# RWKV stage: the gate token-shift mix moved to GpSimd, vector work tied behind the inversion steps, and the operation order rearranged

A Trainium2 kernel in Tile, reviewed for correctness before it was run.

## The reference

~~~python
import math
import jax, jax.numpy as jnp
from jax import lax
import numpy as np
D_MODEL = 1024
BATCH = 1
SEQ = 256
DEPTH = 2
N_MIXERS = 2
N_A_LAYERS = (DEPTH + 1) // 2
N_B_LAYERS = DEPTH // 2
N_VRES = max(N_B_LAYERS - 1, 0)
D_FF = 2816
CHUNK = 128
D_SGU = 2 * D_MODEL
SGU_GROUPS = 16
SGU_GROUP_DIM = D_SGU // SGU_GROUPS
RWKV_HEAD = 64
RWKV_HEADS = D_MODEL // RWKV_HEAD
DECAY_LORA = 64
AAA_LORA = 64
MV_LORA = 32
GATE_LORA = 160
GN_EPS = 64e-5
LN_EPS = 1e-5
DN_ALPHA = (2 * DEPTH) ** 0.25
DN_BETA = (8 * DEPTH) ** -0.25
kernel_name = "hybrid_sgu_rwkv7_macaron_deepnorm"
def layer_norm(x, g, b, eps=LN_EPS):
    xf = x.astype(jnp.float32)
    mu = jnp.mean(xf, axis=-1, keepdims=True)
    var = jnp.mean(jnp.square(xf - mu), axis=-1, keepdims=True)
    return ((xf - mu) * lax.rsqrt(var + eps) * g + b).astype(x.dtype)
def swiglu(x, w_in, w_out):
    gate, up = jnp.split(x @ w_in, 2, axis=-1)
    return (jax.nn.silu(gate) * up) @ w_out
def sgu_mixer(x, w_in, b_in, ln_g, ln_b, w_sp, b_sp, w_out):
    bsz, seq, _ = x.shape
    z = jax.nn.gelu(x @ w_in + b_in, approximate=False)
    u, v = jnp.split(z, 2, axis=-1)
    v = layer_norm(v, ln_g, ln_b)
    n_chunks = seq // CHUNK
    v = v.reshape(bsz, n_chunks, CHUNK, SGU_GROUPS, SGU_GROUP_DIM)
    causal = jnp.tril(jnp.ones((CHUNK, CHUNK), dtype=bool))
    w = jnp.where(causal[None], w_sp, 0)
    mixed = jnp.einsum('gts,bcsgd->bctgd', w, v) + b_sp.T[None, None, :, :, None]
    mixed = mixed.reshape(bsz, seq, D_SGU)
    return (u * mixed) @ w_out
def rwkv7_scan(r, decay, k, v, a, b):
    def step(state, inp):
        r_t, w_t, k_t, v_t, a_t, b_t = inp
        sa = jnp.einsum('bhij,bhj->bhi', state, a_t)
        state = (state * w_t[:, :, None, :] + sa[..., None] * b_t[:, :, None, :]
                 + v_t[..., None] * k_t[:, :, None, :])
        y = jnp.einsum('bhij,bhj->bhi', state, r_t)
        return state, y
    s0 = jnp.zeros(r.shape[1:3] + (RWKV_HEAD, RWKV_HEAD), jnp.float32)
    _, y = lax.scan(step, s0, (r, decay, k, v, a, b))
    return y
def rwkv7_mixer(x, v_first, vres, mu, w_rkv, w0, w1, w2, a0, a1, a2,
                g1, g2, k_k, k_a, r_k, gn_g, gn_b, w_o):
    bsz, seq, d = x.shape
    H, N = RWKV_HEADS, RWKV_HEAD
    xx = jnp.pad(x, ((0, 0), (1, 0), (0, 0)))[:, :-1] - x
    x_rkv = x[None] + xx[None] * mu[:3, None, None, :]
    r, k, v = jnp.einsum('nbsd,nde->nbse', x_rkv, w_rkv)
    xw = x + xx * mu[3]
    xa = x + xx * mu[4]
    xg = x + xx * mu[5]
    w = -jax.nn.softplus(-(w0 + jnp.tanh(xw @ w1) @ w2)) - 0.5
    if vres is None:
        v_first = v
    else:
        v0, v1, v2 = vres
        xv = x + xx * mu[2]
        v = v + (v_first - v) * jax.nn.sigmoid(v0 + (xv @ v1) @ v2)
    a = jax.nn.sigmoid(a0 + (xa @ a1) @ a2)
    g = jax.nn.sigmoid(xg @ g1) @ g2
    kk = (k * k_k).reshape(bsz, seq, H, N).astype(jnp.float32)
    kk = kk / jnp.maximum(jnp.linalg.norm(kk, axis=-1, keepdims=True), 1e-12)
    k = k * (1 + (a - 1) * k_a)
    def heads(z):
        return z.reshape(bsz, seq, H, N).astype(jnp.float32)
    def tmaj(z):
        return jnp.moveaxis(z, 1, 0)
    r_h, k_h, v_h, a_h = heads(r), heads(k), heads(v), heads(a)
    decay = jnp.exp(-jnp.exp(heads(w)))
    y = rwkv7_scan(tmaj(r_h), tmaj(decay), tmaj(k_h), tmaj(v_h), tmaj(-kk), tmaj(kk * a_h))
    y = jnp.moveaxis(y, 0, 1)
    mean = jnp.mean(y, axis=-1, keepdims=True)
    var = jnp.mean(jnp.square(y - mean), axis=-1, keepdims=True)
    y = (y - mean) * lax.rsqrt(var + GN_EPS) * gn_g.reshape(H, N) + gn_b.reshape(H, N)
    bonus = jnp.sum(r_h * k_h * r_k, axis=-1, keepdims=True) * v_h
    out = ((y + bonus).reshape(bsz, seq, d).astype(x.dtype) * g) @ w_o
    return out, v_first
def setup_inputs(seed: int = 0) -> dict:
    key = jax.random.key(seed)
    ks = iter(jax.random.split(key, 40))
    f32 = jnp.float32
    def nrm(shape, scale):
        return jax.random.normal(next(ks), shape, f32) * scale
    def unif(shape, lo, hi):
        return jax.random.uniform(next(ks), shape, f32, lo, hi)
    D = D_MODEL
    NA, NB, NV = N_A_LAYERS, N_B_LAYERS, N_VRES
    return {
        "x": nrm((BATCH, SEQ, D), 1.0),
        "ln_g": 1.0 + nrm((DEPTH, 3, D), 0.02),
        "ln_b": nrm((DEPTH, 3, D), 0.02),
        "ffn_w_in": nrm((DEPTH, 2, D, 2 * D_FF), D ** -0.5),
        "ffn_w_out": nrm((DEPTH, 2, D_FF, D), D_FF ** -0.5 * DN_BETA),
        "sgu_w_in": nrm((NA, D, 2 * D_SGU), D ** -0.5),
        "sgu_b_in": nrm((NA, 2 * D_SGU), 0.02),
        "sgu_ln_g": 1.0 + nrm((NA, D_SGU), 0.02),
        "sgu_ln_b": nrm((NA, D_SGU), 0.02),
        "sgu_w_sp": nrm((NA, SGU_GROUPS, CHUNK, CHUNK), CHUNK ** -0.5),
        "sgu_b_sp": 1.0 + nrm((NA, SGU_GROUPS, CHUNK), 0.02),
        "sgu_w_out": nrm((NA, D_SGU, D), D_SGU ** -0.5 * DN_BETA),
        "rwkv_mu": unif((NB, 6, D), 0.0, 1.0),
        "rwkv_w_rkv": nrm((NB, 3, D, D), D ** -0.5),
        "rwkv_w0": unif((NB, D), -6.0, -1.0),
        "rwkv_w1": nrm((NB, D, DECAY_LORA), D ** -0.5),
        "rwkv_w2": nrm((NB, DECAY_LORA, D), 0.1 * DECAY_LORA ** -0.5),
        "rwkv_a0": nrm((NB, D), 0.1),
        "rwkv_a1": nrm((NB, D, AAA_LORA), D ** -0.5),
        "rwkv_a2": nrm((NB, AAA_LORA, D), 0.5 * AAA_LORA ** -0.5),
        "rwkv_v0": nrm((NV, D), 0.1),
        "rwkv_v1": nrm((NV, D, MV_LORA), D ** -0.5),
        "rwkv_v2": nrm((NV, MV_LORA, D), 0.5 * MV_LORA ** -0.5),
        "rwkv_g1": nrm((NB, D, GATE_LORA), D ** -0.5),
        "rwkv_g2": nrm((NB, GATE_LORA, D), GATE_LORA ** -0.5),
        "rwkv_k_k": 0.85 + nrm((NB, D), 0.02),
        "rwkv_k_a": 1.0 + nrm((NB, D), 0.02),
        "rwkv_r_k": nrm((NB, RWKV_HEADS, RWKV_HEAD), 0.1),
        "rwkv_gn_g": 1.0 + nrm((NB, D), 0.02),
        "rwkv_gn_b": nrm((NB, D), 0.02),
        "rwkv_w_o": nrm((NB, D, D), D ** -0.5 * DN_BETA),
    }
def reference(x, ln_g, ln_b, ffn_w_in, ffn_w_out, sgu_w_in, sgu_b_in, sgu_ln_g, sgu_ln_b,
              sgu_w_sp, sgu_b_sp, sgu_w_out, rwkv_mu, rwkv_w_rkv, rwkv_w0, rwkv_w1, rwkv_w2,
              rwkv_a0, rwkv_a1, rwkv_a2, rwkv_v0, rwkv_v1, rwkv_v2, rwkv_g1, rwkv_g2,
              rwkv_k_k, rwkv_k_a, rwkv_r_k, rwkv_gn_g, rwkv_gn_b, rwkv_w_o):
    v_first = None
    for i in range(DEPTH):
        x = layer_norm(DN_ALPHA * x + 0.5 * swiglu(x, ffn_w_in[i, 0], ffn_w_out[i, 0]),
                       ln_g[i, 0], ln_b[i, 0])
        j = i // N_MIXERS
        if i % N_MIXERS == 0:
            mix = sgu_mixer(x, sgu_w_in[j], sgu_b_in[j], sgu_ln_g[j], sgu_ln_b[j],
                            sgu_w_sp[j], sgu_b_sp[j], sgu_w_out[j])
        else:
            vres = None if v_first is None else (rwkv_v0[j - 1], rwkv_v1[j - 1], rwkv_v2[j - 1])
            mix, v_first = rwkv7_mixer(x, v_first, vres, rwkv_mu[j], rwkv_w_rkv[j], rwkv_w0[j],
                                       rwkv_w1[j], rwkv_w2[j], rwkv_a0[j], rwkv_a1[j], rwkv_a2[j],
                                       rwkv_g1[j], rwkv_g2[j], rwkv_k_k[j], rwkv_k_a[j],
                                       rwkv_r_k[j], rwkv_gn_g[j], rwkv_gn_b[j], rwkv_w_o[j])
        x = layer_norm(DN_ALPHA * x + mix, ln_g[i, 1], ln_b[i, 1])
        x = layer_norm(DN_ALPHA * x + 0.5 * swiglu(x, ffn_w_in[i, 1], ffn_w_out[i, 1]),
                       ln_g[i, 2], ln_b[i, 2])
    return x
_first_inputs = setup_inputs
def setup_inputs(seed=0):
    import zlib
    import numpy as np
    out = dict(_first_inputs(seed))
    spreads = {}
    factors = {'sgu_b_in': 7.761,
     'sgu_ln_g': 29.046,
     'sgu_ln_b': 29.849,
     'sgu_b_sp': 8.0,
     'rwkv_w1': 8.0,
     'rwkv_w2': 8.0,
     'rwkv_a0': 7.104,
     'rwkv_k_k': 24.541,
     'rwkv_k_a': 8.0,
     'rwkv_gn_g': 27.253,
     'rwkv_gn_b': 29.537}
    for name, (base, spread) in spreads.items():
        noise = np.random.default_rng([zlib.crc32(name.encode()), seed]).standard_normal(out[name].shape)
        drawn = base * np.exp(spread * noise) if base else spread * noise
        out[name] = __import__('jax').numpy.asarray(drawn.astype(out[name].dtype))
    for name, factor in factors.items():
        out[name] = (out[name] * factor).astype(out[name].dtype)
    return out
_narrow_inputs = setup_inputs
def setup_inputs(seed=0):
    out = dict(_narrow_inputs(seed))
    wider = {'sgu_b_sp': 3.8, 'rwkv_k_k': 4.03, 'rwkv_gn_g': 3.25, 'rwkv_gn_b': 3.17}
    for name, times in wider.items():
        mean = out[name].mean()
        out[name] = (mean + times * (out[name] - mean)).astype(out[name].dtype)
    return out
_drawn_inputs = setup_inputs
def setup_inputs(seed=0):
    import zlib
    import numpy as np
    out = dict(_drawn_inputs(seed))
    spreads = {}
    factors = {}
    for name, (base, spread) in spreads.items():
        noise = np.random.default_rng([zlib.crc32(name.encode()), seed]).standard_normal(out[name].shape)
        drawn = base * np.exp(spread * noise) if base else spread * noise
        out[name] = __import__('jax').numpy.asarray(drawn.astype(out[name].dtype))
    for name, factor in factors.items():
        out[name] = (out[name] * factor).astype(out[name].dtype)
    return out
~~~

## The kernel before

This version passed the check below.

Parts that the change does not touch are left out, as marked.

~~~python
import contextlib
import math
import numpy as np
import concourse.bacc as bacc
import concourse.bass as bass
import concourse.tile as tile
from concourse import mybir
from concourse.bass_utils import run_bass_kernel_spmd
F32 = mybir.dt.float32
F32R = mybir.dt.float32r
AF = mybir.ActivationFunctionType
ALU = mybir.AluOpType
AX = mybir.AxisListType
PSUM = bass.MemoryType.PSUM
DRAM = bass.MemoryType.DRAM
PE = mybir.EngineType.PE
SP = mybir.EngineType.SP
ENG = {PE, SP}
P = 128
D = 1024
DFF = 2816
NB = DFF // 256
DSGU = 2048
ALPHA = 4 ** 0.25
LN_EPS = 1e-5
GN_EPS = 64e-5
KAPPA = math.exp(-0.5)
NH = 16
LOAD_AHEAD = 8
SPLIT_AHEAD = 5
NOSYNC = mybir.DependencyInfo(mybir.DependencyClass.NoSync, mybir.DependencyReason.DATA)
ONCE = {"mu", "muT", "bsp", "bspT", "wc"}
N_RAW, N_W, N_WX, N_S4 = 4, 4, 6, 22
AHEAD = 4
def consts():
# ... lines 36 to 40 left out
    return {
        "c_ident": np.eye(P, dtype=np.float32),
        "c_tri": tri, "c_mask": mask,
        "c_one": np.ones((1, D), np.float32),
        "c_eye32": np.eye(32, dtype=np.float32).reshape(1, 1024),
    }
class Stream:
    def __init__(self, tc, raw, wh, wl):
# ... lines 49 to 52 left out
        self.ring = [None] * (N_W + N_WX)
    def add(self, parts):
        self.units.append(parts)
        return len(self.units) - 1
# ... lines 57 to 65 left out
    def load(self, now, upto=None):
        while len(self.loaded) < (upto or len(self.units)):
# ... lines 68 to 71 left out
            t = self.raw.tile([P, 1024], F32, tag="raw", name=f"raw{v}")
# ... lines 73 to 75 left out
    def advance(self, now, ahead, upto=None):
# ... lines 77 to 80 left out
        while len(self.done) < min(n, self.top + 1 + ahead, len(self.loaded)):
# ... lines 82 to 92 left out
            h = hp.tile([P, 1024], F32R, tag=f"wh{t}", name=f"wh{u}", bufs=1)
            l = lp.tile([P, 1024], F32R, tag=f"wl{t}", name=f"wl{u}", bufs=1)
# ... lines 95 to 102 left out
class Builder:
# ... lines 104 to 116 left out
    def extra(self, kind):
# ... lines 118 to 120 left out
        pool = self.ext.enter_context(self.tc.tile_pool(name="ext" + kind, bufs=1, reuse_waits="tile"))
        self.ws.ext = pool if kind == "w" else None
        self.xpool = pool if kind == "s" else None
    def op(self, fn, *keys):
        self.ops.append((fn, keys, self.ahead))
    def flush(self):
        if self.late:
            self.op(self.late)
        self.late = None
    def after(self, inst, other):
        self.tc.add_manual_dep(inst.ins, other.ins.name, NOSYNC, reason="slot")
    def w(self, key):
        return self.ws.get(self.uid[key])
    def run(self, first):
        for i, (_, keys, _) in enumerate(self.ops):
            for k in keys:
                if k not in self.uid:
                    self.uid[k] = self.ws.add(self.defs[k])
                    if k[0] in self.native:
                        self.ws.native.add(self.uid[k])
                self.ws.last[self.uid[k]] = i
        self.ws.load(-1, 2)
# ... lines 143 to 146 left out
    def s4(self, name, dt=F32, x=False):
        self.n += 1
        if x:
            return self.xpool.tile([P, 1024], dt, tag="s4x", name=f"{name}_{self.n}", bufs=2 * N_WX)
        return self.sp.tile([P, 1024], dt, tag="s4", name=f"{name}_{self.n}")
    def small(self, name, shape, dt=F32, bufs=2):
        return self.sm.tile(shape, dt, tag=name, name=name, bufs=1 if name in ONCE or name[-1] in "01" else bufs)
    def bank(self, pool, tag, name):
        return pool.tile([P, 512], F32, tag=tag, name=name)
# ... lines 156 to 194 left out
    def moments(self, st, eps):
# ... lines 196 to 198 left out
        ve = self.small("ve", [P, 1])
        nc.vector.tensor_scalar(ve, mv[:, 1:2], eps, None, op0=ALU.add)
        return mv, self.rsqrt(ve, 1)
    def affine(self, y, mv, rs, g, b, out):
        nc = self.nc
        nc.vector.scalar_tensor_tensor(y, y, mv[:, 0:1], g, op0=ALU.subtract, op1=ALU.mult)
        nc.vector.scalar_tensor_tensor(out, y, rs, b, op0=ALU.mult, op1=ALU.add)
    def layer_norm(self, acc, x, c, gb, store=None):
        nc = self.nc
        y = self.s4("y")
        st = self.small("st", [P, 2, 6])
        for n in range(2):
            s = slice(n * 512, n * 512 + 512)
            nc.vector.scalar_tensor_tensor(y[:, s], acc[n], c, x[:, s], op0=ALU.mult, op1=ALU.add)
            nc.vector.bn_stats(st[:, n, :], y[:, s])
        mv, rs = self.moments(st, LN_EPS / (ALPHA * ALPHA))
        xn = self.s4("x")
        for n in range(2):
            s = slice(n * 512, n * 512 + 512)
            self.affine(y[:, s], mv, rs, gb[0][:, s], gb[1][:, s], xn[:, s])
            if store is not None:
                nc.sync.dma_start(store[:, s], xn[:, s])
# ... lines 221 to 233 left out
    def def_cols(self, key, src, cols):
        v = src.rearrange("(k p) f -> p k f", p=P)
        w = 512 // len(cols)
        for u in range(4):
            parts = []
            for i, c in enumerate(cols):
                parts.append((
                    lambda t, i=i, w=w: t.rearrange("p (k g f) -> p k g f", k=2, f=w)[:, :, i, :],
                    v[:, 2 * u:2 * u + 2, c:c + w]))
            self.defs[key, u] = parts
    def keys(self, key):
        return [(key, u) for u in range(4)]
    def def_rows(self, key, src):
        self.defs[key] = [(lambda t: t, src)]
    def proj_both(self, key, xs, done, between=None):
        st = {}
# ... lines 250 to 275 left out
    def ffn(self, i, j, S, hooks=(), store=None):
# ... lines 277 to 291 left out
        def done(c):
            def f(m, ps):
# ... lines 294 to 297 left out
                nc.scalar.activation(hb[:, o + 256:o + 512], ps[:, 0:256], AF.Silu)
                nc.vector.tensor_tensor(hb[:, o:o + 256], hb[:, o + 256:o + 512], ps[:, 256:512], op=ALU.mult)
            return f
        def T(c):
# ... lines 302 to 324 left out
        def ln(m):
            def f():
                S["x"][m] = self.layer_norm(st["acc"][m], S["x"][m], 0.5 / ALPHA, st["gb"], store and store[m])
            return f
        def gb():
            st["gb"] = self.load_gb(i, 2 * j)
        xs = lambda: st["xs"]
        if not self.late:
            self.ahead = 0
        self.op(start)
        self.op(cm(0))
        self.ahead = AHEAD
        self.flush()
        self.proj_seq((tag, "i", 0), 0, xs, done(0))
        self.proj_seq((tag, "i", 1), 0, xs, done(1), {1: [cm(1)]})
# ... lines 340 to 342 left out
        for c in range(2, NB):
            if c == 4:
                self.op(gb)
            if hooks and c in (NB - 5, NB - 3):
                self.op(hooks[c == NB - 3])
# ... lines 348 to 354 left out
        L = NB - 1
# ... lines 356 to 365 left out
    def sgu(self, S):
# ... lines 367 to 401 left out
        def vdone(p):
            def f(m, ps):
                h, s = p // 2, slice((p % 2) * 512, (p % 2) * 512 + 512)
                v = st["v"][m][h][:, s]
                nc.vector.tensor_tensor(v, ps, st["bv"][h][:, s], op=ALU.add)
                nc.scalar.activation(v, v, AF.Gelu)
                nc.vector.bn_stats(st["vst"][m][:, p, :], v)
# ... lines 409 to 428 left out
        def udone(p):
            def f(m, ps):
# ... lines 431 to 435 left out
                h, s = p // 2, slice((p % 2) * 512, (p % 2) * 512 + 512)
                nc.vector.tensor_tensor(u, ps, st["bu"][h][:, s], op=ALU.add)
                nc.scalar.activation(u, u, AF.Gelu)
            return f
        def M(p):
            def f():
                for m in range(2):
# ... lines 443 to 448 left out
                    for i in range(4):
# ... lines 450 to 452 left out
                        nc.vector.scalar_tensor_tensor(u, ps[:, s], st["bsp"][:, g:g + 1], u,
                                                       op0=ALU.add, op1=ALU.mult)
            return f
        def T(p):
# ... lines 457 to 476 left out
        def ln(m):
            def f():
                S["x"][m] = self.layer_norm(st["acc"][m], S["x"][m], 1.0 / ALPHA, st["gb"])
            return f
        def gb():
            st["gb"] = self.load_gb(0, 1)
        xs = lambda: st["xs"]
        self.op(start)
        self.op(cm(0))
        self.flush()
        self.proj_seq(("sv", 0), 0, xs, vdone(0))
        self.op(start2)
# ... lines 489 to 509 left out
        self.proj_both(("su", 3), xs, udone(3), {1: [M(2)], 3: [T(2)]})
        self.op(gb)
        self.ahead = 99
        group(1, M(3), T(3))
# ... lines 514 to 528 left out
    def rwkv(self, S):
        nc = self.nc
        a = {k[5:]: v for k, v in self.a.items() if k.startswith("rwkv_")}
        V, G, A = nc.vector, nc.gpsimd, nc.scalar
        mm = nc.tensor.matmul
        rw = lambda n, h, m: ("rw", n, h, m if {(n, 0), (n, 1)} & NATIVE else 0)
        for n in range(3):
            for h in range(2):
                for m in range(2):
                    self.def_cols(rw(n, h, m), a["w_rkv"][0, n], [h * 512])
                    if (n, m) in NATIVE:
                        self.native.add(rw(n, h, m))
        for k in range(8):
            self.def_rows(("rwo", k), a["w_o"][0, k * P:(k + 1) * P, :])
        st = {"xs": {}, "E": {}, "kk": [None, None], "kp": [None, None], "a": [None, None],
              "R": [None, None], "KB": [None] * 4, "KBT": {}, "A": {}, "VU": [None] * 4, "vb": [None, None],
              "sg": [None, None], "Y": {}, "o": {}, "xf": [None, None], "xx": [None, None]}
        def loads():
            mu = st["mu"] = self.small("mu", [48, P])
            nc.sync.dma_start(mu, a["mu"][0].rearrange("n (k p) -> (n k) p", p=P))
            w = st["w1a1"] = self.s4("w1a1")
            w4 = w.rearrange("p (k i e) -> p k i e", k=8, i=2)
# ... lines 551 to 557 left out
        def start():
            mu, w = st["mu"], st["w1a1"]
            w4 = w.rearrange("p (k i e) -> p k i e", k=8, i=2)
            ps = self.tpb()
            nc.tensor.transpose(ps[:, :48], mu, self.ident[:48, :48])
            muT = self.small("muT", [P, 48])
            V.tensor_copy(muT, ps[:, :48])
            wm = self.s4("w1a1m")
            wm4 = wm.rearrange("p (k i e) -> p k i e", k=8, i=2)
            for k in range(8):
                for i in range(2):
                    c = (3 + i) * 8 + k
                    A.activation(wm4[:, k, i, :], w4[:, k, i, :], AF.Copy, scale=muT[:, c:c + 1])
            st["mu"], st["w1a1"] = muT, (w, wm)
        def lora_g():
            st["g1"] = []
# ... lines 574 to 578 left out
        def lora_g2():
            t = self.s4("g2")
            nc.sync.dma_start(t, a["g2"][0, 0:P, :])
            t2 = self.s4("g2b")
            nc.sync.dma_start(t2[:32, :], a["g2"][0, P:160, :])
            st["g2"] = (t, t2)
        def params(*names):
            def f():
                for n in names:
                    src = a[n][0].rearrange("h j -> (h j)") if n == "r_k" else a[n][0]
                    st[n] = self.bcast(src, n)
            return f
        half = lambda q: slice(q * 512, q * 512 + 512)
        def cm(m, q):
            def f():
                if q == 0:
                    st["xf"][m], st["xx"][m] = self.s4("xf"), self.s4("xx")
                xf, xx = st["xf"][m], st["xx"][m]
                self.transpose8(S["x"][m], lambda q, ps: A.copy(xf[:, half(q)], ps), (q,))
                x3 = xf.rearrange("p (k t) -> p k t", k=8)
                d3 = xx.rearrange("p (k t) -> p k t", k=8)
                k = slice(q * 4, q * 4 + 4)
                V.tensor_tensor(d3[:, k, 1:P], x3[:, k, 0:P - 1], x3[:, k, 1:P], op=ALU.subtract)
                if m == 0:
                    V.tensor_scalar(d3[:, k, 0:1], x3[:, k, 0:1], -1.0, None, op0=ALU.mult)
                else:
                    p3 = st["xf"][0].rearrange("p (k t) -> p k t", k=8)
                    V.tensor_tensor(d3[:, k, 0:1], p3[:, k, P - 1:P], x3[:, k, 0:1], op=ALU.subtract)
            return f
        def mix(n, m, q, out):
            for k in range(4 * q, 4 * q + 4):
                s = slice(k * P, k * P + P)
                V.scalar_tensor_tensor(out[:, s], st["xx"][m][:, s], st["mu"][:, n * 8 + k:n * 8 + k + 1],
                                       st["xf"][m][:, s], op0=ALU.mult, op1=ALU.add)
        def mix_in(n, m, q):
            def f():
                if q == 0:
                    t = st["mix", n, m] = self.s4("mix", x=True)
                    if n > 2 or (n, m) in NATIVE:
                        st["xs"][n, m] = t
                    else:
                        st["xs"][n, m] = self.s4("mh", F32R, x=True), self.s4("ml", F32R, x=True)
                t, xs = st["mix", n, m], st["xs"][n, m]
                mix(n, m, q, t)
                if isinstance(xs, tuple):
                    self.split(xs[0][:, half(q)], xs[1][:, half(q)], t[:, half(q)])
            return f
        def lora1(m):
            def f():
                ps = self.tpb()
                for i, x in enumerate((st["xf"][m], st["xx"][m])):
                    for k in range(8):
                        s = slice(k * P, k * P + P)
                        mm(ps[:, :P], lhsT=st["w1a1"][i][:, s], rhs=x[:, s], start=i + k == 0, stop=i + k == 8)
                th, ah = self.small(f"th{m}", [65, P]), self.small(f"ah{m}", [65, P])
                V.memset(th[64:65, :], 1.0)
                V.memset(ah[64:65, :], 1.0)
                A.activation(th[:64, :], ps[:64, :P], AF.Tanh)
                A.copy(ah[:64, :], ps[64:128, :P])
                st["th", m], st["ah", m] = th, ah
            return f
        def lora2(m, n, name, th):
            def f():
                if n == 0:
                    st[name, m] = self.s4(name)
                ps = self.accb()
                mm(ps, lhsT=st[th, m], rhs=st[name][:65, half(n)], start=True, stop=True)
                A.activation(st[name, m][:, half(n)], ps, AF.Sigmoid)
            return f
        def decay(m, n):
            def f():
                if n == 0:
                    st["E"][m] = [self.s4(e) for e in ("Ep", "Em", "Ex")]
                Ep, Em, Ex = st["E"][m]
                s = half(n)
                ps = self.accb()
                mm(ps, lhsT=self.tri, rhs=st["w2", m][:, s], start=True, stop=True)
# ... lines 656 to 675 left out
        def kdone(h):
            def f(m, ps):
                if h == 0:
                    st["kk"][m], st["kp"][m] = self.s4("kk"), self.s4("kp")
                s = slice(h * 512, h * 512 + 512)
                V.tensor_tensor(st["kk"][m][:, s], ps, st["k_k"][:, s], op=ALU.mult)
                A.copy(st["kp"][m][:, s], ps)
            return f
        heads = lambda t: t.rearrange("p (h j) -> p h j", j=64)
        per_head = lambda t, n=NH: t.unsqueeze(2).broadcast_to([P, n, 64])
        def kprep(m, h):
            def f():
                s = half(h)
                kk, kp, at = st["kk"][m][:, s], st["kp"][m][:, s], st["a2", m][:, s]
                if h == 0:
# ... lines 691 to 693 left out
                ss = self.small("ss", [P, 8])
                V.tensor_reduce(ss, heads(sq), axis=AX.X, op=ALU.add)
                V.tensor_scalar(ss, ss, 1e-24, None, op0=ALU.max)
                rn = self.rsqrt(ss, 8)
                V.scalar_tensor_tensor(sq, at, -1.0, st["k_a"][:, s], op0=ALU.add, op1=ALU.mult)
                V.scalar_tensor_tensor(kp, sq, 1.0, kp, op0=ALU.add, op1=ALU.mult)
                V.tensor_tensor(heads(kk), heads(kk), per_head(rn, 8), op=ALU.mult)
                V.tensor_tensor(at, at, kk, op=ALU.mult)
            return f
        lo, hi = slice(0, 64), slice(64, 128)
        def zb(m, h):
            def f():
                s = half(h)
                Ep, Em, Ex = st["E"][m]
                st["Z", m], st["B", m] = st["kk"][m], st["a2", m]
                kk, bt = st["Z", m][:, s], st["B", m][:, s]
                V.scalar_tensor_tensor(kk, kk, -1.0, Ex[:, s], op0=ALU.mult, op1=ALU.mult)
                V.tensor_tensor(bt, bt, Em[:, s], op=ALU.mult)
            return f
        def kn(m, h):
            def f():
                st["K", m] = st["E"][m][1]
                k = st["K", m][:, half(h)]
                V.tensor_tensor(k, st["kp"][m][:, half(h)], k, op=ALU.mult)
            return f
        def kb(m):
            def f():
                kn, bn = st["K", m], st["B", m]
                k0 = self.s4("KB")
                st["KB"][2 * m] = k0
                G.dma_start(k0[lo, :], kn[lo, :])
                G.dma_start(k0[hi, :], bn[lo, :])
                if m == 0:
                    k1 = self.s4("KB")
                    st["KB"][1] = k1
                    G.dma_start(k1[hi, :], kn[hi, :])
                    G.dma_start(k1[lo, :], bn[hi, :])
            return f
        def rdone(h):
            def f(m, ps):
                if h == 0:
                    st["R"][m] = (st["E"][m][0], self.small(f"bonus{m}", [P, NH]))
                R, bo = st["R"][m]
                rk = self.s4("rk")[:, 0:512]
                s = slice(h * 512, h * 512 + 512)
                V.tensor_tensor(R[:, s], ps, st["E"][m][0][:, s], op=ALU.mult)
                V.tensor_tensor(rk, ps, st["kp"][m][:, s], op=ALU.mult)
                V.tensor_tensor(rk, rk, st["r_k"][:, s], op=ALU.mult)
                V.tensor_reduce(bo[:, h * 8:h * 8 + 8], heads(rk), axis=AX.X, op=ALU.add)
            return f
        def vdone(h):
            def f(m, ps):
                if h == 0:
                    st["vb"][m] = self.s4("vb")
                A.copy(st["vb"][m][:, h * 512:h * 512 + 512], ps)
            return f
        def vu(m, c):
            def f():
                t = st["VU"][2 * m + c] = self.s4("VU")
                r = slice(c * 64, c * 64 + 64)
                A.copy(t[r, :], st["vb"][m][r, :])
            return f
        def bonus(m, n):
            def f():
                if n == 0:
                    st["v", m], st["vb"][m] = st["vb"][m], self.s4("vb")
                v, vb = st["v", m][:, half(n)], st["vb"][m][:, half(n)]
                V.tensor_tensor(heads(vb), heads(v), per_head(st["R"][m][1][:, n * 8:n * 8 + 8], 8), op=ALU.mult)
                V.tensor_tensor(vb, vb, st["gn_b"][:, half(n)], op=ALU.add)
            return f
        def stash(m):
            def f():
                G.dma_start(self.dX[m], S["x"][m])
            return f
        def unstash(m):
            def f():
                S["x"][m] = self.s4("x")
                nc.sync.dma_start(S["x"][m], self.dX[m])
            return f
        def cm_zr(m, z, q):
            def f():
                if z == 0 and q == 0:
                    st["ZR", m] = [self.s4("ZR", x=True) for q in range(2)]
                src = st["R"][m][0] if z else st["Z", m]
                def evac(q, ps):
                    A.copy(st["ZR", m][q].rearrange("p (b c z t) -> p b c z t", b=4, c=2, z=2)[:, :, :, z, :],
                           ps.rearrange("p (b c t) -> p b c t", b=4, c=2))
                self.transpose8(src, evac, (q,))
            return f
        def cm_kb(m, i, q):
            def f():
                if i == 1 and q == 0:
                    st["KBT", m] = [self.s4("KBT") for q in range(2)]
                def evac(q, ps):
                    t = st["KBT", m][q].rearrange("p (b x) -> p b x", b=4)
                    for c in range(2):
                        o = c * P + 64 * (c ^ i)
                        A.copy(t[:, :, o:o + 64], ps.rearrange("p (b x) -> p b x", b=4)[:, :, c * 64:c * 64 + 64])
                self.transpose8(st["KB"[i], m], evac, (q,))
            return f
        def masked(out, ps, mask):
            n = mask.shape[1]
            V.tensor_tensor(out.rearrange("p (h t) -> p h t", t=n), ps.rearrange("p (h t) -> p h t", t=n),
                            mask.unsqueeze(1).broadcast_to([P, 512 // n, n]), op=ALU.mult)
        def ab(m, c):
            def f():
                if c == 0 and m == 0:
                    st["D"], st["Aof"] = self.s4("D"), self.s4("Aof")
                b0 = (m * 16 + c * 8) * 32
                D, Of = (st[k][:, b0:b0 + 256] for k in ("D", "Aof"))
                ps = self.tpb()
                for pr in range(8):
                    for e in range(2):
                        pp = slice(e * 64, e * 64 + 64)
                        o = (pr % 4) * 256 + c * P
                        ob = o + 64 * (1 - c)
                        mm(ps[pp, pr * 64:pr * 64 + 64], lhsT=st["KBT", m][pr // 4][pp, ob:ob + 64],
                           rhs=st["ZR", m][pr // 4][pp, o:o + 64], start=True, stop=True,
                           tile_position=(e * 64, e * 64))
                p3 = ps.rearrange("p (b t) -> p b t", b=8)
                for out, k in ((Of, 32), (D, 0)):
                    V.tensor_tensor(out.rearrange("p (b t) -> p b t", b=8), p3[:, :, k:k + 32],
                                    self.mask[:, k:k + 32].unsqueeze(1).broadcast_to([P, 8, 32]), op=ALU.mult)
                for e in range(2):
                    r = slice(e * 64 + 32, e * 64 + 64)
                    A.copy(D[r, :], Of[r, :])
            return f
        def scores(m, c, q):
            def f():
                ch = 2 * m + c
                if q == 0:
                    st["A"][ch] = [self.s4("A", x=m == 0) for e in range(2)]
                ps = [self.tpb() for e in range(2)]
                for i in range(4):
                    for e in range(2):
                        pp = slice(e * 64, e * 64 + 64)
                        o = i * 256 + c * P
                        mm(ps[e][:, i * P:i * P + P], lhsT=st["KBT", m][q][pp, o:o + P],
                           rhs=st["ZR", m][q][pp, o:o + P], start=True, stop=True, tile_position=(e * 64, 0))
                for e in range(2):
                    masked(st["A"][ch][e][:, q * 512:q * 512 + 512], ps[e], self.mask)
            return f
        def inv_eye():
            st["H"] = self.s4("H")
            nc.sync.dma_start(st["H"], a_eye.partition_broadcast(P))
        def inv_load():
            st["M"] = self.s4("M")
            V.transpose(st["M"].rearrange("p (s t) -> p t s", s=32), st["D"].rearrange("p (b t) -> p t b", b=32))
        def inv_step(s):
            def f():
                if s == 0:
                    st["T1"] = self.small("T1", [P, 256])
                M3, H3 = (st[k].rearrange("p (s t) -> p s t", s=32) for k in "MH")
                n = 31 - s
                hv, tv = H3[:, 0:s + 1, s + 1:32], st["T1"][:, :(s + 1) * n].rearrange("p (s t) -> p s t", t=n)
                V.tensor_tensor(tv, H3[:, 0:s + 1, s:s + 1].broadcast_to([P, s + 1, n]),
                                M3[:, s:s + 1, s + 1:32].broadcast_to([P, s + 1, n]), op=ALU.mult)
                V.tensor_tensor(hv, hv, tv, op=ALU.add)
            return f
        def inv_zero():
            st["Hf"] = [self.s4("Hf", x=True) for m in range(2)]
            for t in st["Hf"]:
                G.memset(t, 0.0)
        def inv_out():
            H = st["H"]
            st["G"] = self.s4("G")
            V.transpose(st["G"].rearrange("p (b s) -> p s b", b=32), H.rearrange("p (s t) -> p s t", s=32))
            st["Hd"] = self.s4("Hd")
            V.transpose(st["Hd"].rearrange("p (b t) -> p t b", b=32), H.rearrange("p (s t) -> p t s", s=32))
        def inv_fill(m):
            def f():
                for blk in (1, 0):
                    for e in range(2):
                        r = slice(e * 64 + blk * 32, e * 64 + blk * 32 + 32)
                        out = st["Hf"][m].rearrange("p (b t) -> p b t", t=64)[r, :, blk * 32:blk * 32 + 32]
                        src = st["Hd"][r, m * 512:m * 512 + 512].rearrange("p (b t) -> p b t", t=32)
                        (A.copy if e else V.tensor_copy)(out, src)
            return f
        def offdiag(m):
            def f():
                if m == 0:
                    st["Q"] = self.s4("Q")
                Q = st["Q"]
                ps = self.tpb()
                for b in range(16):
                    for e in range(2):
                        r0, q0 = e * 64, e * 64 + 32
# ... lines 881 to 887 left out
        def offdiag2(m):
            def f():
                Q = st["Q"]
# ... lines 891 to 902 left out
            return f
        par = lambda h: slice((h % 2) * 64, (h % 2) * 64 + 64)
        col = lambda h: slice((h // 2) * 64, (h // 2) * 64 + 64)
        class Chunk:
            def __init__(c_, ch):
# ... lines 908 to 919 left out
            def av(c_):
# ... lines 921 to 924 left out
                X = c_.X = self.small("X", [P, 512])
                A.copy(X, ps)
            def x(c_):
                if c_.ch:
                    ps, S0 = self.mmb(), st["S", c_.ch]
                    for h in range(NH):
                        mm(ps[par(h), col(h)], lhsT=c_.zr(h, 0), rhs=S0[par(h), col(h)], start=True, stop=True,
                           tile_position=((h % 2) * 64, (h % 2) * 64))
                    V.tensor_tensor(c_.X, c_.X, ps, op=ALU.add)
            def rs(c_):
                if c_.c == 0:
# ... lines 936 to 951 left out
            def s(c_):
# ... lines 953 to 956 left out
                S1 = st["S", c_.ch + 1] = self.small("S", [P, 512])
                wc = st["wc"][:, c_.ch, :].unsqueeze(2).broadcast_to([P, 8, 64])
                s3, p3 = S1.rearrange("p (b i) -> p b i", b=8), ps.rearrange("p (b i) -> p b i", b=8)
                if c_.ch:
                    V.tensor_tensor(S1, ps, st["S", c_.ch], op=ALU.add)
                    V.tensor_tensor(s3, s3, wc, op=ALU.mult)
                else:
                    V.tensor_tensor(s3, p3, wc, op=ALU.mult)
            def y(c_):
                for h in range(NH):
# ... lines 967 to 985 left out
        def gate(m, n):
            def f():
# ... lines 988 to 991 left out
                ps = self.tpb()
                mm(ps, lhsT=gT[:, 0:P], rhs=st["g2"][0][:, s], start=True, stop=False)
                mm(ps, lhsT=gT[0:32, P:2 * P], rhs=st["g2"][1][:32, s], start=False, stop=True)
                A.copy(st["g", m][:, s], ps)
            return f
        def outn(m, e):
            def f():
                if e == 0:
                    st["yc", m], st["on", m] = self.s4("yc"), self.s4("o")
                pe = lambda t: t.rearrange("p (b e j) -> p b e j", b=8, e=2)[:, :, e, :]
                Y = heads(st["Y"][m][e])
                yn, q = pe(st["yc", m]), pe(st["on", m])
                s1 = self.small("sa", [P, 8])
                V.tensor_reduce(s1, Y, axis=AX.X, op=ALU.add)
                V.tensor_scalar(s1, s1, 1.0 / 64, None, op0=ALU.mult)
                V.tensor_tensor(yn, Y, per_head(s1, 8), op=ALU.subtract)
                A.activation(q, yn, AF.Square)
                s2 = self.small("sb", [P, 8])
                V.tensor_reduce(s2, q, axis=AX.X, op=ALU.add)
                V.tensor_scalar(s2, s2, 1.0 / 64, GN_EPS, op0=ALU.mult, op1=ALU.add)
                rs = self.rsqrt(s2, 8)
                V.tensor_tensor(yn, yn, per_head(rs, 8), op=ALU.mult)
            return f
        def outg(m, n):
            def f():
                s = slice(n * 512, n * 512 + 512)
                yn = st["yc", m][:, s]
                V.tensor_tensor(yn, yn, st["gn_g"][:, s], op=ALU.mult)
                V.tensor_tensor(yn, yn, st["vb"][m][:, s], op=ALU.add)
                V.tensor_tensor(st["on", m][:, s], yn, st["g", m][:, s], op=ALU.mult)
            return f
        def out_cm(m, q):
            def f():
# ... lines 1025 to 1027 left out
                h, l = st["o"][m]
                self.transpose8(st["on", m], lambda q, ps: self.split(h[:, half(q)], l[:, half(q)], ps), (q,))
            return f
        def O(k, m):
# ... lines 1032 to 1039 left out
        def ln(m):
            def f():
                S["x"][m] = self.layer_norm(st["acc", m], S["x"][m], 1.0 / ALPHA, st["gb"])
            return f
        def gb():
            st["gb"] = self.load_gb(1, 1)
        a_eye, a_one = self.a["c_eye32"][0], self.a["c_one"]
        DX, DW = A, nc.sync
        C = [Chunk(ch) for ch in range(4)]
# ... lines 1049 to 1090 left out
        for i in range(31):
            ops[f"i{i}"] = inv_step(i)
        for n in ("k_k", "k_a", "r_k", "gn_b", "gn_g"):
            ops["p:" + n] = params(n)
        ops.update({"iload": inv_load, "ih": inv_eye, "iout": inv_out, "hz": inv_zero, "g1": lora_g, "g2": lora_g2, "gb": gb,
                    "xw": lambda: self.extra("w")})
        def emit(started):
            if not started:
                self.op(loads)
                self.op(start)
            self.ws.shut.append(len(self.ops))
            self.op(lambda: self.extra("s"))
            for t in ORDER.split():
                if t == "flush":
                    self.flush()
                else:
                    self.op(ops[t], *keys.get(t, ()))
            self.late = ops["ln1"]
        return (loads, start), emit
def body(tc, nc, stages, **a):
    with contextlib.ExitStack() as es:
        pool = lambda name, bufs, **k: es.enter_context(tc.tile_pool(name=name, bufs=bufs, **k))
# ... lines 1113 to 1118 left out
        for n in ("ident", "tri", "mask"):
            setattr(b, n, pools["cp"].tile([P, P], F32, name=n))
        b.mhalf = pools["cp"].tile([P, 16], F32, name="mhalf")
        nc.vector.memset(b.mhalf, -0.5)
        dp = pool("dp", 1, space=DRAM)
        b.dW = dp.tile([4, 1024], F32, name="dW")
        b.dX = dp.tile([2, P, 1024], F32, name="dX")
        x = a["x"].rearrange("b (m p) d -> (b m) p d", p=P)
        o = a["out"].rearrange("b (m p) d -> (b m) p d", p=P)
        S = {"x": []}
        es.enter_context(tc.manual_schedule(engines=ENG))
        for m in range(2):
            S["x"].append(b.s4("x"))
        nc.sync.dma_start(S["x"][0][:, 0:512], x[0][:, 0:512])
        nc.sync.dma_start(b.ident, a["c_ident"])
        nc.sync.dma_start(S["x"][0][:, 512:D], x[0][:, 512:D])
        def rest():
            nc.sync.dma_start(S["x"][1], x[1])
            for n in ("tri", "mask"):
                nc.sync.dma_start(getattr(b, n), a["c_" + n])
        if "rwkv" in stages:
            hooks, emit = b.rwkv(S)
        for s, t in zip(stages, stages[1:] + type(stages)([None])):
            if s[0] == "f":
                b.ffn(int(s[1]), int(s[2]), S, hooks if t == "rwkv" else (), None if t else o)
            elif s == "sgu":
                b.sgu(S)
            else:
                emit(s != stages[0])
        b.flush()
        b.extra("w")
        b.run(rest)
        b.ext.close()
ORDER = """
p:k_k cm00 cm01 l1_0 lw00 mixK00 flush mixK01 K000 K001 cm10 cm11 la00 lw01 dec00 p:k_a dec01 dc0 mixK10 p:gn_g
l1_1 mixV00 la01 la10 lw10 mixK11 K010 kp00 K011 lw11 zb00 kp10 K100 K101 kp01 dec10 zb01 cZ00 K110 hz cB00 dw0
dec11 dc1 K111 zb10 la11 kp11 mixV01 V000 kn10 cB10 mixR00 mixG00 cB01 mixR01 V001 g1 zb11 ih kn11 kn00 cZ01 p:r_k
ab00 R000 mixG01 cZ10 R001 cZ11 cB11 ab01 cR00 mixR10 V100 ab10 ab11 iload i0 i1 i2 i3 R100 i4 i5 cK00 sc000 i6 i7
kn01 R101 dw1 mixV10 cK10 mixV11 mixG10 p:gn_b i8 i9 cR01 V101 i10 i11 cK01 sc001 i12 i13 V010 i14 i15 i16 mixG11 st0
V011 i17 i18 cK11 i19 i20 V110 i21 rs0 kb1 g2 i22 i23 i24 i25 g1_0 i26 i27 kb0 i28 i29 i30 iout V111 vu00 hf0 av0
od0 od1 hf1 sc010 oe0 oe1 mixR11 st1 x0 sc011 u0 vu01 g1_1 gb R010 s0 R011 cR10 av1 vu10 x1 R110 bo00 bo01 u1 rs1 R111
ga00 s1 cR11 sc100 y0 vu11 sc101 y1 av2 ga01 x2 rs2 u2 sc110 un0 on00 on01 og00 y2 bo10 s2 sc111 av3 ga10 og01 x3
rs3 u3 ga11 bo11 y3 oc00 O00 O10 on10 on11 oc01 O20 un1 og10 O30 og11 xw O40 O50 O60 O70 oc10 ln0 oc11 O01 O11 O21
O31 O41 O51 O61 O71
"""
NATIVE = {(0, 0), (0, 1), (2, 0), (2, 1)}
STAGES = ("f00", "sgu", "f01", "f10", "rwkv", "f11")
def kernel(**inputs):
    arrays = {k: np.asarray(v) for k, v in inputs.items()}
    arrays = {k: v for k, v in arrays.items() if v.size}
    arrays.update(consts())
    nc = bacc.Bacc("TRN2", target_bir_lowering=False, num_devices=1)
    aps = {}
    for k, v in arrays.items():
        aps[k] = nc.dram_tensor(k, list(v.shape), mybir.dt.from_np(v.dtype), kind="ExternalInput").ap()
    shape = arrays["x"].shape
    aps["out"] = nc.dram_tensor("out", list(shape), F32, kind="ExternalOutput").ap()
    with tile.TileContext(nc) as tc:
        body(tc, nc, STAGES, **aps)
    r = run_bass_kernel_spmd(nc, [arrays], core_ids=[0])
    return r.results[0]["out"]
~~~

## The change

The change aims to keep the serial chain of 31 triangular-inversion steps on the vector engine from being delayed by other vector work. It moves the token-shift mix for the gate (`n == 5`) to GpSimd as a multiply and an add. It also adds scheduling-only edges so that mixes, receptance products and masked scores traced after a step are issued behind that step. `ORDER` is rearranged so that the residual stash frees its tiles earlier, the group-norm parameters load later, and projections and gate work fill the tensor engine while the inversion runs.

~~~diff
--- before.py
+++ after.py
@@ -605,12 +605,18 @@
                     p3 = st["xf"][0].rearrange("p (k t) -> p k t", k=8)
                     V.tensor_tensor(d3[:, k, 0:1], p3[:, k, P - 1:P], x3[:, k, 0:1], op=ALU.subtract)
             return f
         def mix(n, m, q, out):
+            if n == 5:
+                k3 = lambda t: t[:, half(q)].rearrange("p (k t) -> p k t", k=4)
+                mu = st["mu"][:, n * 8 + 4 * q:n * 8 + 4 * q + 4].unsqueeze(2).broadcast_to([P, 4, P])
+                G.tensor_tensor(k3(out), k3(st["xx"][m]), mu, op=ALU.mult)
+                G.tensor_tensor(out[:, half(q)], out[:, half(q)], st["xf"][m][:, half(q)], op=ALU.add)
+                return
             for k in range(4 * q, 4 * q + 4):
                 s = slice(k * P, k * P + P)
-                V.scalar_tensor_tensor(out[:, s], st["xx"][m][:, s], st["mu"][:, n * 8 + k:n * 8 + k + 1],
-                                       st["xf"][m][:, s], op0=ALU.mult, op1=ALU.add)
+                behind(V.scalar_tensor_tensor(out[:, s], st["xx"][m][:, s], st["mu"][:, n * 8 + k:n * 8 + k + 1],
+                                              st["xf"][m][:, s], op0=ALU.mult, op1=ALU.add))
         def mix_in(n, m, q):
             def f():
                 if q == 0:
                     t = st["mix", n, m] = self.s4("mix", x=True)
@@ -735,9 +741,9 @@
                     st["R"][m] = (st["E"][m][0], self.small(f"bonus{m}", [P, NH]))
                 R, bo = st["R"][m]
                 rk = self.s4("rk")[:, 0:512]
                 s = slice(h * 512, h * 512 + 512)
-                V.tensor_tensor(R[:, s], ps, st["E"][m][0][:, s], op=ALU.mult)
+                behind(V.tensor_tensor(R[:, s], ps, st["E"][m][0][:, s], op=ALU.mult))
                 V.tensor_tensor(rk, ps, st["kp"][m][:, s], op=ALU.mult)
                 V.tensor_tensor(rk, rk, st["r_k"][:, s], op=ALU.mult)
                 V.tensor_reduce(bo[:, h * 8:h * 8 + 8], heads(rk), axis=AX.X, op=ALU.add)
             return f
@@ -792,10 +798,10 @@
                 self.transpose8(st["KB"[i], m], evac, (q,))
             return f
         def masked(out, ps, mask):
             n = mask.shape[1]
-            V.tensor_tensor(out.rearrange("p (h t) -> p h t", t=n), ps.rearrange("p (h t) -> p h t", t=n),
-                            mask.unsqueeze(1).broadcast_to([P, 512 // n, n]), op=ALU.mult)
+            behind(V.tensor_tensor(out.rearrange("p (h t) -> p h t", t=n), ps.rearrange("p (h t) -> p h t", t=n),
+                                   mask.unsqueeze(1).broadcast_to([P, 512 // n, n]), op=ALU.mult))
         def ab(m, c):
             def f():
                 if c == 0 and m == 0:
                     st["D"], st["Aof"] = self.s4("D"), self.s4("Aof")
@@ -847,10 +853,13 @@
                 n = 31 - s
                 hv, tv = H3[:, 0:s + 1, s + 1:32], st["T1"][:, :(s + 1) * n].rearrange("p (s t) -> p s t", t=n)
                 V.tensor_tensor(tv, H3[:, 0:s + 1, s:s + 1].broadcast_to([P, s + 1, n]),
                                 M3[:, s:s + 1, s + 1:32].broadcast_to([P, s + 1, n]), op=ALU.mult)
-                V.tensor_tensor(hv, hv, tv, op=ALU.add)
-            return f
+                st["step"] = V.tensor_tensor(hv, hv, tv, op=ALU.add)
+            return f
+        def behind(inst):
+            if "step" in st:
+                self.after(inst, st["step"])
         def inv_zero():
             st["Hf"] = [self.s4("Hf", x=True) for m in range(2)]
             for t in st["Hf"]:
                 G.memset(t, 0.0)
@@ -1149,15 +1158,15 @@
         b.extra("w")
         b.run(rest)
         b.ext.close()
 ORDER = """
-p:k_k cm00 cm01 l1_0 lw00 mixK00 flush mixK01 K000 K001 cm10 cm11 la00 lw01 dec00 p:k_a dec01 dc0 mixK10 p:gn_g
-l1_1 mixV00 la01 la10 lw10 mixK11 K010 kp00 K011 lw11 zb00 kp10 K100 K101 kp01 dec10 zb01 cZ00 K110 hz cB00 dw0
+p:k_k cm00 cm01 l1_0 lw00 mixK00 flush mixK01 K000 K001 cm10 cm11 la00 lw01 dec00 p:k_a dec01 dc0 mixK10
+l1_1 mixV00 la01 la10 lw10 mixK11 K010 kp00 K011 lw11 zb00 kp10 K100 st0 K101 st1 kp01 dec10 zb01 cZ00 K110 cB00 dw0
 dec11 dc1 K111 zb10 la11 kp11 mixV01 V000 kn10 cB10 mixR00 mixG00 cB01 mixR01 V001 g1 zb11 ih kn11 kn00 cZ01 p:r_k
-ab00 R000 mixG01 cZ10 R001 cZ11 cB11 ab01 cR00 mixR10 V100 ab10 ab11 iload i0 i1 i2 i3 R100 i4 i5 cK00 sc000 i6 i7
-kn01 R101 dw1 mixV10 cK10 mixV11 mixG10 p:gn_b i8 i9 cR01 V101 i10 i11 cK01 sc001 i12 i13 V010 i14 i15 i16 mixG11 st0
-V011 i17 i18 cK11 i19 i20 V110 i21 rs0 kb1 g2 i22 i23 i24 i25 g1_0 i26 i27 kb0 i28 i29 i30 iout V111 vu00 hf0 av0
-od0 od1 hf1 sc010 oe0 oe1 mixR11 st1 x0 sc011 u0 vu01 g1_1 gb R010 s0 R011 cR10 av1 vu10 x1 R110 bo00 bo01 u1 rs1 R111
+ab00 R000 mixG01 cZ10 R001 cZ11 cB11 ab01 cR00 mixR10 ab10 ab11 iload i0 mixG10 mixG11 g1_0 i1 i2 R100 mixV10 i3 i4 cK00 sc000 i5 mixV11 i6
+cK10 V100 i7 i8 kn01 i9 V101 i10 i11 i12 i13 R101 dw1 cK01 i14 i15 i16 cR01 hz V010 i17 i18 i19 i20 i21 sc001 g1_1 i22 mixR11 i23
+V011 cK11 i24 i25 rs0 kb1 g2 i26 i27 V110 i28 i29 i30 kb0 iout V111 vu00 hf0 av0
+od0 od1 hf1 sc010 oe0 oe1 x0 sc011 u0 p:gn_b vu01 gb R010 s0 p:gn_g R011 cR10 av1 vu10 x1 R110 bo00 bo01 u1 rs1 R111
 ga00 s1 cR11 sc100 y0 vu11 sc101 y1 av2 ga01 x2 rs2 u2 sc110 un0 on00 on01 og00 y2 bo10 s2 sc111 av3 ga10 og01 x3
 rs3 u3 ga11 bo11 y3 oc00 O00 O10 on10 on11 oc01 O20 un1 og10 O30 og11 xw O40 O50 O60 O70 oc10 ln0 oc11 O01 O11 O21
 O31 O41 O51 O61 O71
 """
~~~

## The check

The check is the build for the chip, then a run in the instruction-level simulator with its race detector on. The run must end, and the outputs must be finite and agree with the reference within bounds. The ways it can end:

A. it passes
B. a data race: two accesses to the same memory (SBUF, PSUM or DRAM) that nothing orders, a PSUM bank conflict among them
C. a semaphore race: a wait that different increments can meet, or an increment or clear that is not ordered with a wait and can change what the wait sees
D. deadlock or hang: instructions wait on each other for ever, whether the build finds the cycle, the simulator stops, or the run times out
E. NaN or inf turns up in an output or on the way
F. wrong values: finite, but they differ from the reference by more than the check allows
G. a read of memory that was never written or still holds another tile's data, or an access out of bounds
H. the build refuses the kernel: no space, an operand or instruction that the hardware rules do not allow, or a check of the builder such as low-precision accumulation
I. the chip stops the program with an error

## The review, before the run

**Order and definitions.** The old and new `ORDER` hold the same tokens, each once.
- `st0` and `st1` follow all four `cm` ops. After that only the stash reads `S["x"]` until the unstash.
- `mixG01` and `g1` precede `g1_0`; `mixG11` precedes `g1_1`.
- `mixV11` precedes `V010`, and `mixR11` precedes `R010`.
- `cK01` and `cR01` precede `sc001`; `hz` precedes `hf0`.
- `p:gn_b` precedes `bo00`, and `p:gn_g` precedes `og00`.
- `behind` is defined below its users but is a closure name resolved when the ops run.

**Edges.** `behind` only acts `if "step" in st`, and it points at an already traced step, so every edge goes backward in program order. Both ends are vector instructions, so a NoSync edge suffices. The step chain needs only `M`, `H` and `T1`. `M` comes from `D`, written by `ab00`–`ab11`, all before `i0`. Holding `sc000` behind `i4` or `R101` behind `i13` keeps PSUM banks busy for longer, but no step waits for a later PE instruction. No cycle arises.

**Slots, tag `s4x` (12).** Live counts:
- After `mixK10`: 5.
- After `cZ11` and `mixR10`: 8.
- After `mixG10`: 9. `g1_0` returns one, and `mixV10` makes 9 again.
- `sc000`: 11. `V101` and `R101` bring it to 9.
- `hz`: 11. G1 and V1 leave, and `sc010` makes 11.

It never passes 12.

**Slots, tag `s4` (22).** This is the tight one, because `behind` removes freedom the scheduler had to run `mixR11` early and free `xf1`/`xx1`. The counts assume parameters also live in `s4`, because their helper is not shown.
- `kp10`: 21. The stash and `kp01` give 18, `dec10` makes 21, and `cB00` stays at 21.
- `g1`: 21. After `ih` and `p:r_k`: 21, with `kk0` freed by `cZ01`.
- `ab00` wants `Aof` and `D`, reaching 23 in pure program order. `mixG01` frees `xf0` and `xx0`. It now runs on GpSimd, carries no edge and waits on nothing later, so `D` gets its slot and 21 remain.
- `R001` with `rk`: 22. `cZ11` frees one, and `cB11` makes 21.
- `iload`: `D` and `M` together make 22, then 21.
- `R101` with `rk`: 22, then `kp0` leaves. `cR01`, `g1_1` and `mixR11` free about five more before `kb1`, `g2`, `kb0` and `iout`.

The old order also held `gn_g` here, with the stash much later, so the new one is looser at each of these points. From `p:gn_g` on, the live sets match the old ones.

**GpSimd mix.** `out`, `xx`, `xf` and `mu` are SBUF tiles, so the PSUM ban does not matter. The views are `[P, 4, 128]`, and `mu` is `[P, 4]` broadcast along the last axis, matching the old per-`k` scalar. The second op works in place on the same partitions. The Trainium skill's "GPSIMD Engine Reference" warns of cores reading partitions that another core wrote; that does not occur here, and Tile tracks the dependence. The Trainium skill's "SBUF — State Buffer" describes an exclusive shared port with the vector engine, which costs time only. The arithmetic is still an fp32 product and sum.

**PSUM and weight stream.** `R100` now stays open across `V100`/`V101`; the old order held `V100` open across `R100`/`R101`. Two projection groups are open at once in both. R and V units are keyed per `m`, each is used by one op, and ids follow op order, so the four-slot ring retires them in sequence.

**DRAM.** `dX` is a tracked tile written by `stash` and read by `unstash`, which comes later. `dc` still reads `Ep` before `rdone` overwrites it.

**Least trust:** `D`/`M` allocation from `ab00` to `iload`. It has no spare slot, and hidden helpers could add a tile.

Chances: A 86%, B 2%, C 1%, D 6%, E 0.5%, F 1.5%, G 1%, H 1.5%, I 0.5%.

Forecast: A

## The result

The version passed the check.

## An earlier try

An earlier version of this change deadlocked:

~~~text
DeadlockException: Deadlock detected!
Tile M_192_6407 (needed by I-6408, InstStreamTranspose from kernel.py::841) is waiting for a slot of tag 's4' of pool 'sp' (bufs=22); all of that tag's slots are held by Aof_187_6263, D_186_6262, Em_154_5916, Em_169_6106, Ep_153_5915, Ep_168_6105, H_184_6250, KBT_175_6139, KBT_176_6140, KBT_177_6204, KBT_178_6205, a2_152_5908, a2_162_5974, g1_182_6244, g1_183_6246, gn_g_160_5941, kp_149_5887, kp_166_6037, r_k_185_6260, vb_181_6238, xf_150_5890, xx_151_5891.
Tile raw268_6475 (needed by I-6476, InstDMACopy from kernel.py::74) is waiting for a slot of tag 'raw' of pool 'wraw' (bufs=4); all of that tag's slots are held by raw264_6316, raw265_6318, raw266_6419, raw267_6421.
Tile tp_6461 (needed by I-6462, InstMatmult from kernel.py::176) is waiting for a slot of tag 'tp' (without tag= or offset=, a tile's tag is its name) of pool 'tp' (bufs=2); all of that tag's slots are held by tp_6441, tp_6442.
If the tiles on a line above must be live at the same time, raise bufs= for their tag or give some of them another tag.
  line 1179, in kernel: with tile.TileContext(nc) as tc:
~~~

From that version to this one:

~~~diff
--- before.py
+++ after.py
@@ -600,18 +600,24 @@
                 k = slice(q * 4, q * 4 + 4)
                 V.tensor_tensor(d3[:, k, 1:P], x3[:, k, 0:P - 1], x3[:, k, 1:P], op=ALU.subtract)
                 if m == 0:
                     V.tensor_scalar(d3[:, k, 0:1], x3[:, k, 0:1], -1.0, None, op0=ALU.mult)
                 else:
                     p3 = st["xf"][0].rearrange("p (k t) -> p k t", k=8)
                     V.tensor_tensor(d3[:, k, 0:1], p3[:, k, P - 1:P], x3[:, k, 0:1], op=ALU.subtract)
             return f
         def mix(n, m, q, out):
+            if n == 5:
+                k3 = lambda t: t[:, half(q)].rearrange("p (k t) -> p k t", k=4)
+                mu = st["mu"][:, n * 8 + 4 * q:n * 8 + 4 * q + 4].unsqueeze(2).broadcast_to([P, 4, P])
+                G.tensor_tensor(k3(out), k3(st["xx"][m]), mu, op=ALU.mult)
+                G.tensor_tensor(out[:, half(q)], out[:, half(q)], st["xf"][m][:, half(q)], op=ALU.add)
+                return
             for k in range(4 * q, 4 * q + 4):
                 s = slice(k * P, k * P + P)
                 behind(V.scalar_tensor_tensor(out[:, s], st["xx"][m][:, s], st["mu"][:, n * 8 + k:n * 8 + k + 1],
                                               st["xf"][m][:, s], op0=ALU.mult, op1=ALU.add))
         def mix_in(n, m, q):
             def f():
                 if q == 0:
                     t = st["mix", n, m] = self.s4("mix", x=True)
                     if n > 2 or (n, m) in NATIVE:
@@ -1147,25 +1153,25 @@
             elif s == "sgu":
                 b.sgu(S)
             else:
                 emit(s != stages[0])
         b.flush()
         b.extra("w")
         b.run(rest)
         b.ext.close()
 ORDER = """
-p:k_k cm00 cm01 l1_0 lw00 mixK00 flush mixK01 K000 K001 cm10 cm11 la00 lw01 dec00 p:k_a dec01 dc0 mixK10 p:gn_g
-l1_1 mixV00 la01 la10 lw10 mixK11 K010 kp00 K011 lw11 zb00 kp10 K100 K101 kp01 dec10 zb01 cZ00 K110 hz cB00 dw0
+p:k_k cm00 cm01 l1_0 lw00 mixK00 flush mixK01 K000 K001 cm10 cm11 la00 lw01 dec00 p:k_a dec01 dc0 mixK10
+l1_1 mixV00 la01 la10 lw10 mixK11 K010 kp00 K011 lw11 zb00 kp10 K100 st0 K101 st1 kp01 dec10 zb01 cZ00 K110 cB00 dw0
 dec11 dc1 K111 zb10 la11 kp11 mixV01 V000 kn10 cB10 mixR00 mixG00 cB01 mixR01 V001 g1 zb11 ih kn11 kn00 cZ01 p:r_k
-ab00 R000 mixG01 cZ10 R001 cZ11 cB11 ab01 cR00 mixR10 ab10 ab11 iload i0 i1 R100 mixV10 i2 i3 cK00 sc000 i4 mixV11 i5
-cK10 i6 V100 i7 i8 kn01 i9 V101 i10 i11 i12 R101 dw1 p:gn_b cK01 i13 i14 i15 cR01 V010 i16 i17 i18 sc001 st0 i19 i20
-V011 cK11 i21 i22 rs0 kb1 g2 V110 i23 i24 i25 g1_0 i26 i27 i28 i29 i30 kb0 iout V111 vu00 hf0 av0
-od0 od1 hf1 sc010 oe0 oe1 mixG10 mixG11 mixR11 st1 x0 sc011 u0 vu01 g1_1 gb R010 s0 R011 cR10 av1 vu10 x1 R110 bo00 bo01 u1 rs1 R111
+ab00 R000 mixG01 cZ10 R001 cZ11 cB11 ab01 cR00 mixR10 ab10 ab11 iload i0 mixG10 mixG11 g1_0 i1 i2 R100 mixV10 i3 i4 cK00 sc000 i5 mixV11 i6
+cK10 V100 i7 i8 kn01 i9 V101 i10 i11 i12 i13 R101 dw1 cK01 i14 i15 i16 cR01 hz V010 i17 i18 i19 i20 i21 sc001 g1_1 i22 mixR11 i23
+V011 cK11 i24 i25 rs0 kb1 g2 i26 i27 V110 i28 i29 i30 kb0 iout V111 vu00 hf0 av0
+od0 od1 hf1 sc010 oe0 oe1 x0 sc011 u0 p:gn_b vu01 gb R010 s0 p:gn_g R011 cR10 av1 vu10 x1 R110 bo00 bo01 u1 rs1 R111
 ga00 s1 cR11 sc100 y0 vu11 sc101 y1 av2 ga01 x2 rs2 u2 sc110 un0 on00 on01 og00 y2 bo10 s2 sc111 av3 ga10 og01 x3
 rs3 u3 ga11 bo11 y3 oc00 O00 O10 on10 on11 oc01 O20 un1 og10 O30 og11 xw O40 O50 O60 O70 oc10 ln0 oc11 O01 O11 O21
 O31 O41 O51 O61 O71
 """
 NATIVE = {(0, 0), (0, 1), (2, 0), (2, 1)}
 STAGES = ("f00", "sgu", "f01", "f10", "rwkv", "f11")
 def kernel(**inputs):
     arrays = {k: np.asarray(v) for k, v in inputs.items()}
     arrays = {k: v for k, v in arrays.items() if v.size}
~~~

## Which parts matter

Each of these was run through the same check:

- the change without its part at lines 609 to 612 (from `for k in range(4 * q, 4 * q + 4):`) of the kernel before: passed the check
- the change without its part at lines 739 to 739 (from `V.tensor_tensor(R[:, s], ps, st["E"][m][0][:, s], op=ALU.mult)`) of the kernel before: passed the check
- the change without its part at lines 796 to 797 (from `V.tensor_tensor(out.rearrange("p (h t) -> p h t", t=n), ps.rearrange("`) of the kernel before: passed the check

## Why

The change touches slots more than data, so the slot counts decide, and the earlier try shows which count was tight.

**The `M` slot.** In code order, `iload` first writes `M`. All 22 holders named in the deadlock message were first written before it: they hold slots, tiles of one tag get their slots in code order, and their second numbers are below that of `M_192_6407`. `xf_150` and `xx_151` belong to m = 1: `kp_149` comes from the pair `K000 K001`, and `cm10` is the next op in `ORDER` to allocate `xf` and `xx`.

The last reader of those two tiles is `mixR11`. In the try it stood after `iout`, and `behind` tied it to an inversion step. Every step needs `M`, so `M` waited for slots whose release stood behind `M`. `g1_182` and `g1_183` were in the same position: `g1_1` needs `mixG11`, which in the try was a vector op tied behind the last step. In the code shown, `gn_g_160` is read in `outg` alone, much later.

In this version `p:gn_g` stands after `s0`, so `gn_g` is first written after `M`. The try's holders without it number 21, and `M` becomes the 22nd of `bufs=22`. That leaves no spare slot. One more parameter loaded before `iload`, or `p:gn_g` left on the first line of `ORDER`, would by this count fill the tag again. A run with only that token moved: not run.

**After `M`.** The shown reader of `D` after `ab` is `inv_load`, so `D` can go next. Further down, `mixG10 mixG11` follow `i0` and run on GpSimd. The `n == 5` branch returns before `behind`, so the gate mix carries no edge. `g1_1` and `mixR11` now come before `kb1`, `g2`, `kb0` and `iout`, which need new `s4` slots. `mixR11` still waits for a step, but for `i22` and not `i30`. `p:gn_b` also moved past the steps.

**The other two lines of the message.** They concern `raw` and `tp`. The tensor and sync queues follow code order (`ENG = {PE, SP}`), and `masked` reads PSUM banks behind a step. These waits are consistent with being consequences of the blocked `M`; nothing shown tests them apart. Here the edge of `sc000` points at `i4`; in the try it pointed at `i3`. The steps use vector instructions on `M`, `H` and `T1`, so no step reads the result of a tensor instruction traced after `ab11`.

**The edges.** `behind` points only at a step already traced. The mixes, `R` products and masked scores that carry it are all vector instructions, so the NoSync edge joins two instructions of one engine. Leaving out each of the three parts that add the edge, one at a time, also passed, so none of the three is needed by itself for the check. The part in `mix`, lines 609 to 612, takes the GpSimd branch away together with the edge. They restrict the schedule.

**The GpSimd mix.** The multiply uses `mu` as `[P, 4, P]`, one scalar per partition and block, as the old loop did. The add then works in place on the same partitions. All operands are SBUF tiles. An index one block too low in `n * 8 + 4 * q` would give finite but wrong gate values.

**Not settled.** Helpers and some lines that define the ops are left out, so the exact `s4` level after `iload` is an estimate. Which of the regrouped tokens after `iload` are necessary, given that `p:gn_g` moved, is not run.

## On a chip

The pass does not show whether the inversion chain gets faster: the Trainium skill's "SBUF — State Buffer" says a vector instruction with two SBUF inputs and a GpSimd instruction that reads SBUF contend for a port, and the one that starts second blocks until the first finishes. That affects time, not values. For agreement of the values on a chip, nothing is shown.

## The review in hindsight

The forecast was right. The deciding step was to count tag `s4` against 22 and to put the least trust in "`D`/`M` allocation from `ab00` to `iload`", with `M` as the 22nd tile. The earlier deadlock happened at exactly that tile, and its holder list without `gn_g` gives the same number. The list also confirms the assumption that parameters live in `s4`, and fits the remark that `behind` stops `mixR11` from freeing `xf1` and `xx1` early.

Two of its reasons are true but do not set this version apart from the try. It says that `mixG01` "now runs on GpSimd, carries no edge". That op is traced before `i0`, when `"step" in st` is still false, so the vector form would have carried no edge either; the try's holders include no m = 0 `xf` or `xx`. It also credits the earlier stash. In the try `st0` and `st1` stood late in `ORDER`, yet no `x` tile is among the holders. GpSimd is not in `ENG`, so the stash could already move ahead. The argument from the old order, "the new one is looser at each of these points", is also incomplete, because the old order had no `behind` edges; the absolute count carried the case.

## What to carry to other kernels

When scheduling edges are added to readers of a tile, recount the slots of that tile's tag. An edge that makes the last reader wait for a step keeps the slot until that step, and if the step needs a slot of the same tag and no other tile of the tag can release one first, the build deadlocks. Look first for tiles loaded long before their first use, such as parameters, and move the load past the tight point. Ops that release slots should stand ahead of the allocations that need them and carry no edge to a step behind those allocations.
